# A change to a kernel

A Trainium2 kernel in raw Bass. Each change is traced through the code before it is run; then its result is given, and at the end why.

## The inputs

From the reference program:

~~~python
D_MODEL = 1024
BATCH = 1
SEQ = 128
DEPTH = 4
DEC_BATCH = 1
DEC_SEQ = 512
PAST_LEN = 128
GRID_W = 64
N_MIXERS = 3
N_HEADS = 16
N_KV_HEADS = 4
HEAD_DIM = D_MODEL // N_HEADS
Q_PER_KV = N_HEADS // N_KV_HEADS
QKV_DIM = (N_HEADS + 2 * N_KV_HEADS) * HEAD_DIM
WINDOW = 128
BLOCK = 128
ROPE_THETA = 10000.0
POOL_WINDOWS = (2, 4, 8, 16)
N_POOL_GROUPS = 4
POOL_GROUP_DIM = D_MODEL // N_POOL_GROUPS
N_FFT_GROUPS = 4
FFT_GROUP_DIM = D_MODEL // N_FFT_GROUPS
D_FF = ((8 * D_MODEL // 3 + 127) // 128) * 128
CONV_W = 3
EPS = 1e-6
NEG_INF = -1e30
N_ATTN_LAYERS = (DEPTH + 2) // 3
N_POOL_LAYERS = (DEPTH + 1) // 3
N_FFT_LAYERS = DEPTH // 3
kernel_name = 'hybrid_diffusion_prefix_trunk_step'
_drawn_inputs = setup_inputs
def setup_inputs(seed: int = 0) -> dict:
    key = jax.random.key(seed)
    ks = jax.random.split(key, 24)
    def nrm(k, shape, scale=1.0):
        return jax.random.normal(k, shape, jnp.float32) * scale
    cache_shape = (DEC_BATCH, N_ATTN_LAYERS, PAST_LEN, N_KV_HEADS, HEAD_DIM)
    return {
        'x_prompt': nrm(ks[0], (BATCH, SEQ, D_MODEL)),
        'x_sample': nrm(ks[1], (DEC_BATCH, DEC_SEQ, D_MODEL)),
        'cache_k': nrm(ks[2], cache_shape),
        'cache_v': nrm(ks[3], cache_shape),
        'c': nrm(ks[4], (DEC_BATCH, D_MODEL)),
        'c_ctx': nrm(ks[5], (D_MODEL,)),
        'norm_mix': 1.0 + nrm(ks[6], (DEPTH, D_MODEL), 0.1),
        'norm_ffn': 1.0 + nrm(ks[7], (DEPTH, D_MODEL), 0.1),
        'ada_w': nrm(ks[8], (DEPTH, D_MODEL, 6 * D_MODEL), 0.5 * D_MODEL ** -0.5),
        'ada_b': nrm(ks[9], (DEPTH, 6 * D_MODEL), 0.02),
        'attn_w_qkv': nrm(ks[10], (N_ATTN_LAYERS, D_MODEL, QKV_DIM), D_MODEL ** -0.5),
        'attn_q_norm': 1.0 + nrm(ks[11], (N_ATTN_LAYERS, HEAD_DIM), 0.1),
        'attn_k_norm': 1.0 + nrm(ks[12], (N_ATTN_LAYERS, HEAD_DIM), 0.1),
        'attn_sink': nrm(ks[13], (N_ATTN_LAYERS, N_HEADS)),
        'attn_w_o': nrm(ks[14], (N_ATTN_LAYERS, N_HEADS * HEAD_DIM, D_MODEL), (N_HEADS * HEAD_DIM) ** -0.5),
        'pool_w': nrm(ks[15], (N_POOL_LAYERS, N_POOL_GROUPS, POOL_GROUP_DIM, POOL_GROUP_DIM), POOL_GROUP_DIM ** -0.5),
        'pool_scale': 1.0 + nrm(ks[16], (N_POOL_LAYERS, D_MODEL), 0.1),
        'fnet_w': nrm(ks[17], (N_FFT_LAYERS, D_MODEL, D_MODEL), D_MODEL ** -0.5),
        'ffn_w_in': nrm(ks[18], (DEPTH, D_MODEL, 2 * D_FF), D_MODEL ** -0.5),
        'ffn_conv_w': nrm(ks[19], (DEPTH, CONV_W, 2 * D_FF), CONV_W ** -0.5),
        'ffn_conv_b': nrm(ks[20], (DEPTH, 2 * D_FF), 0.02),
        'ffn_w_out': nrm(ks[21], (DEPTH, D_FF, D_MODEL), D_FF ** -0.5),
    }
def setup_inputs(seed=0):
    import zlib
    import numpy as np
    out = dict(_drawn_inputs(seed))
    spreads = {}
    factors = {'cache_k': 3.174, 'attn_q_norm': 8.0, 'attn_sink': 8.0, 'ffn_conv_b': 5.079}
    for name, (base, spread) in spreads.items():
        noise = np.random.default_rng([zlib.crc32(name.encode()), seed]).standard_normal(out[name].shape)
        drawn = base * np.exp(spread * noise) if base else spread * noise
        out[name] = __import__('jax').numpy.asarray(drawn.astype(out[name].dtype))
    for name, factor in factors.items():
        out[name] = (out[name] * factor).astype(out[name].dtype)
    return out
~~~

## The kernel

This version passes the check below. Parts that the changes do not touch are left out, as marked.

~~~python
from contextlib import ExitStack
import numpy as np
import concourse.bass as bass
from concourse import mybir
F32 = mybir.dt.float32
F32R = mybir.dt.float32r
ALU = mybir.AluOpType
ACT = mybir.ActivationFunctionType
P = 128
D = 1024
KT = D // P
LAT, CTX = 512, 128
LAT0, CTX0 = 1, 514
NT = 644
NH = NT // 2
DEPTH = 4
KINDS = ("attn", "pool", "fnet", "attn")
HD = 64
NHEADS = 16
FF = 2816
FT = FF // P
HALF = FT // 2
AW = 256
NCH = 6 * D // AW
CT = AW // P
EPS = 1e-6
NEG = -1e30
WINDOWS = (2, 4, 8, 16)
REACH = 8
POOL_SPAN = [(max(P * b - REACH, 0), min(P * (b + 1) + REACH, LAT)) for b in range(LAT // P)]
POOL_AT = (0, P + REACH, P + REACH, 2 * P + 3 * REACH, 3 * P + 4 * REACH)
POOL_COLS = 4 * P + 4 * REACH
MIX_UNITS = {"attn": 20, "pool": 0, "fnet": 8}
FFN_UNITS = 2 * (2 * HALF + KT)
FIRST_CHUNKS = 2 * D // AW
# ... lines 36 to 39 left out
STREAMS = ((LAT0, LAT, 0), (CTX0, CTX, 1))
class Chain:
    def __init__(self, eng, sem):
        self.eng, self.sem, self.n, self.off = eng, sem, 0, 0
    def link(self, ins):
        self.n += 1
        ins.then_inc(self.sem, 1)
        self.eng.wait_ge(self.sem, self.n + self.off)
    def enter(self, i, per):
        self.off, self.start, self.per = i * per, self.n, per
    def leave(self, iterations):
        assert self.n - self.start == self.per
        self.off, self.n = 0, self.start + self.per * iterations
def build(nc, t):
    with ExitStack() as ctx:
        def sb(name, shape, dt=F32, stack=None):
            return (stack or ctx).enter_context(nc.sbuf_tensor(name, shape, dt))
        def sem(name):
            return ctx.enter_context(nc.semaphore(name))
# ... lines 59 to 72 left out
        pool_scale = sb("pool_scale", [P, KT, 2])
        pool_gate = sb("pool_gate", [P, KT, 2])
        conv = sb("conv", [P, DEPTH * 2 * FT, 4])
        head_gain = sb("head_gain", [P, 2, 2])
        sink = sb("sink", [P, 2, NHEADS])
        neg_sink = sb("neg_sink", [P, 2, NHEADS])
        ones = sb("ones", [P, 1])
        two_heads = sb("two_heads", [P, 2])
        ident = sb("ident", [P, P])
        pick = sb("pick", [P, 2])
        eps = sb("eps", [P, 1])
        u_pad = [sb(f"u_pad{s}", [P, NT + 2]) for s in range(2)]
        rstd = sb("rstd", [P, NT])
        rms = sb("rms", [P, 5, 2])
        inv_rms = sb("inv_rms", [P, 5, 2])
        with ExitStack() as a:
            sq = [sb(f"sq{s}", [P, NT], F32, a) for s in range(2)]
            sq_sum = sb("sq_sum", [P, NT], F32, a)
            inv_wide = sb("inv_wide", [P, 5, P], F32, a)
            sb("unused", [P, NT - 5 * P], F32, a)
            xn = [sb(f"xn{s}", [P, NT], F32, a) for s in range(2)]
        with ExitStack() as a:
            conv_out = [sb(f"conv_out{s}", [P, NT], F32, a) for s in range(2)]
            gate_act = sb("gate_act", [P, NT], F32, a)
            prod = sb("prod", [P, NT], F32, a)
            scaled = [sb(f"scaled{s}", [P, NT], F32, a) for s in range(2)]
        tmp_store = sb("tmp_store", [P, 6 * (NT + 12)])
        with ExitStack() as a:
            f_hi = sb("f_hi", [P, HALF, NT], F32R, a)
            f_lo = sb("f_lo", [P, HALF, NT], F32R, a)
        with ExitStack() as a:
            qkv = sb("qkv", [P, 12, NT], F32, a)
            v_tok = sb("v_tok", [P, 5, 256], F32, a)
            ck = sb("ck", [P, 2, P], F32, a)
            cv = sb("cv", [P, 256], F32, a)
            rope_cos = sb("rope_cos", [P, LAT], F32, a)
            rope_sin = sb("rope_sin", [P, LAT], F32, a)
            band = sb("band", [P, 512], F32, a)
            swapped = sb("swapped", [P, LAT], F32, a)
            prob = [[sb(f"prob{s}{hd}", [P, 512], F32, a) for hd in range(2)] for s in range(2)]
            probT = [[sb(f"probT{s}{hd}", [P, 512], F32, a) for hd in range(2)] for s in range(2)]
            stat = sb("stat", [P, 2, 2, 8], F32, a)
        with ExitStack() as a:
            z = [sb(f"z{s}", [P, 5 * P], F32, a) for s in range(2)]
            h_whole = sb("h_whole", [P, KT, NT], F32, a)
            sb("unused_pool", [P, 2 * HALF * NT + 16 - 10 * P - KT * NT], F32, a)
            pool_tab = sb("pool_tab", [P, 4, POOL_COLS], F32, a)
        with ExitStack() as a:
            tab_hi = sb("tab_hi", [P, 10, 512], F32R, a)
            tab_lo = sb("tab_lo", [P, 10, 512], F32R, a)
            ctx_tab = sb("ctx_tab", [P, 256], F32, a)
            sb("unused_fnet", [P, 768], F32, a)
            with ExitStack() as b:
                ab_hi = sb("ab_hi", [P, 4, 512], F32R, b)
                ab_lo = sb("ab_lo", [P, 4, 512], F32R, b)
                ab_ctx = sb("ab_ctx", [P, 512], F32, b)
            tab_raw = sb("tab_raw", [P, 10, 512], F32, a)
        stage_store = sb("stage_store", [P, 64 * 256 + 64])
        assert stage_store is not None and tmp_store is not None
        ps = ctx.enter_context(nc.psum_tensor("ps", [P, 8, 512], F32))
        INV_LAT, INV_CTX, ADA_ROWS, ADA_COLS = 4, 5, 6, 7
        SUMS = slice(256, 266)
# ... lines 135 to 153 left out
        qkv_out = sem("qkv_out")
# ... lines 155 to 172 left out
        v_turned = sem("v_turned")
        v_ready = sem("v_ready")
        s_done = sem("s_done")
        max_made = sem("max_made")
        exp_made = sem("exp_made")
        p_ready = sem("p_ready")
        t_done = sem("t_done")
        pt_made = sem("pt_made")
        o_done = sem("o_done")
        oh_made = sem("oh_made")
        ol_made = sem("ol_made")
        pool_in = sem("pool_in")
        w_pool_in = sem("w_pool_in")
# ... lines 186 to 197 left out
        dve_own = sem("dve_own")
        def wait_taken(eng, u):
            eng.wait_ge(taken[u % 2], u // 2 + 1)
        def sq_base(layer, second):
            return SQ0[layer] + (KT + (10 if KINDS[layer] == "attn" else 0) if second else 0)
        def low_base(layer, second):
            return KT * (2 * layer + second - (layer > 1 or (layer == 1 and second)))
        def rms_base(layer, second):
            return RMS0[layer] + (1 + (10 if KINDS[layer] == "attn" else 0) if second else 0)
        def last_update(layer, second, kk):
            return UNIT0[layer] + (MIX_UNITS[KINDS[layer]] if second else 0) - KT + kk
        def explicit(layer, second):
            return KINDS[layer] in ("pool", "fnet") and not second
        def halves(ap):
            return ap.rearrange("p (a b) -> p a b", a=2)
        def z_product(s):
            return ps[:].rearrange("p b n -> p (b n)")[:, (4 + 2 * s) * 512:(4 + 2 * s) * 512 + 5 * P]
        def product(s):
            return ps[:, 2 * s:2 * s + 2, 0:NH]
        units = []
        for layer, kind in enumerate(KINDS):
# ... lines 219 to 228 left out
        CONSTS = ((cond, "cond"), (ada_bias, "ada_bias"), (gains, "gains"), (pool_scale, "pool_scale"),
                  (pick, "pick"), (two_heads, "two_heads"), (ident, "ident"), (conv, "conv"),
                  (head_gain, "head_gain"), (sink, "sink"))
        JOINED = ((LAT0, CTX0 - LAT0, 0), (CTX0, CTX, 1))
        PADS = ((0, LAT0), (LAT0 + LAT, 1), (CTX0 + CTX, NT - CTX0 - CTX))
        N_SETUP = 5 + 2 * len(PADS)
        STAGE_IN = (5, 5, 5, 10)
        TOKEN_BLOCKS = [LAT0 + P * n for n in range(LAT // P)] + [CTX0]
        KEYS = ((128, 384), (0, 384), (0, 384), (0, 256), (128, 256))
        BLOCKS = ((1, 2, 3), (0, 1, 2, 3), (0, 1, 2, 3), (0, 1, 3), (1,))
        WORK = [(nb, tile) for nb in range(5) for tile in range(KT)]
        block = ctx.enter_context(nc.Block())
        @block.sync
        def _(sp):
            def load_unit(u, par, k, src):
                if not isinstance(u, int) or u >= 2:
                    sp.wait_ge(lo_made, u - 1)
                sp.dma_start(w_raw[par][:, 0:k, :], src).then_inc(raw_in[par], 16)
            def load_units(u0, n):
                for u in range(u0, u0 + n):
                    k, arr, row = units[u]
                    load_unit(u, u % 2, k, arr[row].rearrange("p (k c) -> p k c", k=k))
            def load_chunk(c, par, src):
                if not isinstance(c, int) or c >= 2:
                    sp.wait_ge(ada_mm, c - 1)
                sp.dma_start(ada_w[par][:], src).then_inc(ada_in[par], 16)
            def chunk_rows(c):
                return t["ada_w"][c].rearrange("p (k c) -> p k c", k=KT)
            def looped(arr, k, row):
                return arr[bass.ds(row, 1)].rearrange("a p (k c) -> p (a k) c", k=k)
# ... lines 259 to 266 left out
            for layer, kind in enumerate(KINDS):
# ... lines 268 to 284 left out
                if kind == "attn":
                    sp.wait_ge(qk_ready, 10 * (a + 1))
                    sp.wait_ge(qkv_out, 12 * (a + 1))
                    sp.dma_start(t["new_k"][a], qkv[:, K0:K0 + 2, CTX0:CTX0 + CTX]).then_inc(out_sent, 16)
                    sp.dma_start(t["new_v"][a], qkv[:, V0:V0 + 2, CTX0:CTX0 + CTX]).then_inc(out_sent, 16)
# ... lines 290 to 324 left out
        def _(pool):
            pool.memset(ones[:], 1.0).then_inc(setup_done, 1)
            pool.memset(eps[:], EPS).then_inc(setup_done, 1)
            pool.sem_inc(conv_done, 2)
            pool.sem_inc(prod_made, 1)
            pool.sem_inc(fl_made, 1)
            for s in range(2):
                pool.memset(u_pad[s][:], 0.0).then_inc(setup_done, 1)
            pool.memset(rstd[:], 1.0).then_inc(setup_done, 1)
            for hx in (h_hi, h_lo):
                for a0, n in PADS:
                    pool.memset(hx[:, :, a0:a0 + n].bitcast(F32), 0.0).then_inc(setup_done, 1)
            for layer in range(DEPTH):
                for second in (False, True):
                    m = 2 * layer + second
                    for kk in range(1, KT):
                        pool.wait_ge(sq_made, sq_base(layer, second) + kk + 1)
                        if kk > 1:
                            pool.wait_ge(sq_added, (KT - 1) * m + kk - 1)
                        pool.tensor_tensor(sq_sum[:], sq_sum[:], sq[kk % 2][:], ALU.add).then_inc(sq_added, 1)
        @block.tensor
        def _(pe):
            def unit(u, par, k, rhs, ready=None, prior=None, middle=None):
                pe.wait_ge(lo_made, u + 1)
                if prior is None or not isinstance(prior, int) or prior > 0:
                    pe.wait_ge(taken[par], prior)
                for kk in range(k):
                    if middle and kk == k // 2:
                        middle()
                    if ready:
                        ready(kk)
                    b_hi, b_lo = rhs(kk)
                    for n, (w, b) in enumerate(((w_hi, b_hi), (w_hi, b_lo), (w_lo, b_hi))):
                        for hf in range(2):
                            mm = pe.matmul(ps[:, 2 * par + hf, 0:NH], w[par][:, kk, :],
                                           b[:, hf * NH:(hf + 1) * NH],
                                           start=(kk == 0 and n == 0), stop=(kk == k - 1 and n == 2))
                mm.then_inc(unit_done, 1)
            def h_tiles(kk):
                return h_hi[:, kk, :], h_lo[:, kk, :]
            def f_tiles(kk):
                return f_hi[:, kk, :], f_lo[:, kk, :]
            def unit_pair(u, layer, second):
                def tile(s, kk):
                    if kk == 0:
                        pe.wait_ge(lo_made, u + s + 1)
# ... lines 371 to 390 left out
            def block_sums(src, sel, cols):
                for tb in range(5):
                    at = TOKEN_BLOCKS[tb]
                    c0 = SUMS.start + 2 * tb
                    mm = pe.matmul(ps[:, INV_CTX, c0:c0 + cols], src[:, at:at + P], sel, start=True, stop=True)
                return mm
            def turn_back(r):
                pe.wait_ge(inv_made, r + 1)
                for tb in range(5):
                    out = ps[:, INV_LAT, tb * P:(tb + 1) * P] if tb < 4 else ps[:, INV_CTX, 0:P]
                    mm = pe.transpose(out, inv_wide[:, tb, :], ident[:])
                mm.then_inc(inv_turned, 1)
            def sum_squares(layer, second):
                m = 2 * layer + second
                pe.wait_ge(sq_added, (KT - 1) * (m + 1))
                if m:
                    pe.wait_ge(rstd_made, m)
                if second and KINDS[layer] == "attn":
                    pe.wait_ge(ol_made, 40 * (layer // 3 + 1))
                block_sums(sq_sum, ones[:], 1).then_inc(sum_done, 1)
            def sum_heads(layer, i):
                a = layer // 3
                pe.wait_ge(sq_made, SQ0[layer] + KT + i + 1)
                pe.wait_ge(rstd_made, 2 * layer + 1)
                if i:
                    pe.wait_ge(qk_normed, 10 * a + i)
                block_sums(sq[i % 2], two_heads[:], 2).then_inc(heads_summed, 1)
            def turn_heads(layer, i):
                turn_back(RMS0[layer] + 1 + i)
            def ada_multiply(c, par, turn):
                pe.wait_ge(ada_in[par], turn * 16 + 16)
                if not isinstance(c, int) or c >= 1:
                    pe.wait_ge(ada_row, c)
                for r in range(2):
                    for j in range(4):
                        mm = pe.matmul(ps[32 * j:32 * j + 32, ADA_ROWS, 0:AW], cond_act[:, 4 * r + j, :],
                                       ada_w[par][:, 4 * r + j, :], start=(r == 0), stop=(r == 1),
                                       skip_group_check=True)
                mm.then_inc(ada_mm, 1)
            def ada_turn(c):
                pe.wait_ge(ada_row, c + 1)
                if not isinstance(c, int) or c >= 1:
                    pe.wait_ge(ada_done, c)
                for n in range(CT):
                    mm = pe.matmul(ps[:, ADA_COLS, 2 * n:2 * n + 2], ada_rows[:, n * P:(n + 1) * P], pick[:],
                                   start=True, stop=True)
                mm.then_inc(ada_col, 1)
# ... lines 438 to 445 left out
            for layer, kind in enumerate(KINDS):
                u0 = UNIT0[layer]
                def first_layers_chunk(n):
                    c = FIRST_CHUNKS + n
                    if layer == 0 and c < NCH:
                        ada_multiply(c, c % 2, c // 2)
                    if layer == 0 and n and c - 1 < NCH:
                        ada_turn(c - 1)
# ... lines 454 to 456 left out
                if kind == "attn":
# ... lines 458 to 483 left out
                    w0 = 40 * a
                    def scores(w):
                        nb, tile = WORK[w - w0]
                        ga = tile // 4
                        if w - w0 >= 2:
                            pe.wait_ge(max_made, 2 * (w - 1))
                        pe.wait_ge(qk_ready, 10 * a + tile + 3)
                        for hd in range(2):
                            rows = slice(HD * hd, HD * hd + HD)
                            q = qkv[rows, Q0 + tile, TOKEN_BLOCKS[nb]:TOKEN_BLOCKS[nb] + P]
                            out = ps[:, 2 * (w % 2) + hd, :]
                            lo, hi = KEYS[nb]
                            first = TOKEN_BLOCKS[nb] + lo - P
                            mm = pe.matmul(out[:, lo:hi], q, qkv[rows, K0 + ga, first:first + hi - lo],
                                           start=True, stop=True)
                            if nb < 4:
                                mm = pe.matmul(out[:, 384:512], q, ck[rows, ga, :], start=True, stop=True)
                            mm.then_inc(s_done, 1)
                    def turn(w):
                        nb, _ = WORK[w - w0]
                        for hd in range(2):
                            pe.wait_ge(p_ready, 2 * w + hd + 1)
                            if w == w0:
                                pe.wait_ge(qk_normed, 10 * (a + 1))
                            if w - w0 >= 1:
                                pe.wait_ge(pt_made, 2 * (w - 1) + hd + 1)
                            for b in BLOCKS[nb]:
                                mm = pe.transpose(ps[:, 4 + hd, b * P:(b + 1) * P],
                                                  prob[w % 2][hd][:, b * P:(b + 1) * P], ident[:])
                            mm.then_inc(t_done, 1)
                    def values(w):
                        nb, tile = WORK[w - w0]
                        ga = tile // 4
                        if w - w0 >= 2:
                            pe.wait_ge(ol_made, w - 1)
                        pe.wait_ge(pt_made, 2 * w + 2)
                        for b in BLOCKS[nb]:
                            for hd in range(2):
                                kv = slice(HD * (2 * ga + hd), HD * (2 * ga + hd + 1))
                                v = cv[:, kv] if b == 3 else v_tok[:, nb - 1 + b, kv]
                                mm = pe.matmul(ps[HD * hd:HD * hd + HD, 6 + w % 2, 0:P], v,
                                               probT[w % 2][hd][:, b * P:(b + 1) * P],
                                               start=(b == BLOCKS[nb][0]), stop=(b == BLOCKS[nb][-1]))
                        mm.then_inc(o_done, 1)
                    for w in range(w0, w0 + 42):
                        if w < w0 + 40:
                            scores(w)
                        if w - w0 >= 2:
                            values(w - 2)
                        if 1 <= w - w0 <= 40:
                            turn(w - 1)
                    pe.wait_ge(ol_made, 40 * (a + 1))
                    for n in range(12, 20):
# ... lines 537 to 646 left out
                    def gated(kk):
                        pe.wait_ge(fl_made, fl0 + kk + 2)
# ... lines 649 to 657 left out
        def _(act):
            def split_hi(u, par, k, turn):
                if not isinstance(u, int) or u >= 2:
                    act.wait_ge(unit_done, u - 1)
                act.wait_ge(raw_in[par], turn * 16 + 16)
                act.activation(w_hi[par][:, 0:k, :], w_raw[par][:, 0:k, :], ACT.Copy).then_inc(hi_made, 1)
            def split_next(u):
                if u + 2 < len(units):
                    split_hi(u + 2, u % 2, units[u + 2][0], (u + 2) // 2)
            def square_free(layer, second, kk):
                m = 2 * layer + second
                if kk == 0:
                    if m:
                        act.wait_ge(sum_done, m)
                elif kk >= 3:
                    act.wait_ge(sq_added, (KT - 1) * m + kk - 2)
                elif m:
                    act.wait_ge(sq_added, (KT - 1) * m)
                    if second and KINDS[layer] == "attn":
                        act.wait_ge(heads_summed, 10 * (layer // 3 + 1))
            def square(kk, src):
                dst = sq_sum if kk == 0 else sq[kk % 2]
                act.activation(dst[:], src, ACT.Square).then_inc(sq_made, 1)
            def square_tile(layer, second, kk):
                if layer == 0 and not second:
                    act.wait_ge(x_in, 16)
                elif KINDS[layer] == "pool" and second:
                    act.wait_ge(pool_taken, kk + 1)
                else:
                    wait_taken(act, last_update(layer, second, kk))
                square_free(layer, second, kk)
                square(kk, x[:, kk, :])
            def root(i, done, used, scale, cols):
                act.wait_ge(done, used)
                if i:
                    act.wait_ge(inv_made, i)
                act.activation(rms[:, :, 0:cols],
                               ps[:, INV_CTX, SUMS].rearrange("p (b c) -> p b c", c=2)[:, :, 0:cols], ACT.Sqrt,
                               bias=eps[:, 0:1], scale=scale).then_inc(rms_made, 1)
            def gained(layer, second, tiles):
                m = 2 * layer + second
                shift = 24 if second else 0
                for kk in tiles:
                    if kk == 0:
                        act.wait_ge(gain_made, m + 1)
                        act.activation(h_hi[:, :, SH0:NT], mods[layer % 2][:, shift:shift + KT, :], ACT.Copy)
                    for at, n, cnd in STREAMS:
                        op = act.activation(h_hi[:, kk, at:at + n], x[:, kk, at:at + n], ACT.Identity,
                                            scale=gain_now[:, kk, cnd:cnd + 1])
                    op.then_inc(hh_made, 1)
            def norm(layer, second, first=0):
                m = 2 * layer + second
                if not explicit(layer, second):
                    gained(layer, second, range(first, KT))
                root(rms_base(layer, second), sum_done, m + 1, 1.0 / D, 1)
            def shifted(layer, tiles):
                md = mods[layer % 2]
                for kk in tiles:
                    act.wait_ge(xn_made, KT * (layer - 1) + kk + 1)
                    for at, n, cnd in STREAMS:
                        dst = h_whole if KINDS[layer] == "pool" else h_hi
                        op = act.activation(dst[:, kk, at:at + n], xn[kk % 2][:, at:at + n], ACT.Identity,
                                            bias=md[:, kk, cnd:cnd + 1])
                    op.then_inc(hh_made, 1)
            def high_tables(rows):
                for n in rows:
                    act.wait_ge(tab_in[0 if n < 4 else 1], 16)
                    act.activation(tab_hi[:, n, :], tab_raw[:, (n + 6) % 10, :], ACT.Copy).then_inc(tabh_made, 1)
# ... lines 726 to 732 left out
            for layer, kind in enumerate(KINDS):
                u0 = UNIT0[layer]
                norm(layer, False, 1 if layer and not explicit(layer, False) else 0)
                if kind == "attn":
                    a = layer // 3
                    for n in range(12):
                        i = n - K0
                        if i >= 1:
                            root(RMS0[layer] + i, heads_summed, 10 * a + i, 1.0 / HD, 2)
                        split_next(u0 + n)
                        wait_taken(act, u0 + n)
# ... lines 744 to 747 left out
                        for at, nn, cnd in JOINED:
                            src, bias = scaled[n % 2][:, at:at + nn], scaled[n % 2][:, SH0 + cnd:SH0 + cnd + 1]
                            if i >= 0:
                                op = act.activation(sq[i % 2][:, at:at + nn], src, ACT.Square, bias=bias)
                                if cnd:
                                    op.then_inc(sq_made, 1)
                            op = act.activation(qkv[:, n, at:at + nn], src, ACT.Identity, bias=bias)
                        op.then_inc(qkv_out, 1)
                    root(RMS0[layer] + 10, heads_summed, 10 * (a + 1), 1.0 / HD, 2)
                    w0 = 40 * a
                    def exps(w):
                        nb, tile = WORK[w - w0]
                        ga, r = tile // 4, tile % 4
                        lo, hi = KEYS[nb]
                        hi = 512 if nb < 4 else hi
                        for hd in range(2):
                            head = 8 * ga + 4 * hd + r
                            st = stat[:, w % 2, hd, :]
                            act.wait_ge(max_made, 2 * w + hd + 1)
                            act.activation(prob[w % 2][hd][:, lo:hi], prob[w % 2][hd][:, lo:hi], ACT.Exp,
                                           bias=st[:, 1:2], scale=HD ** -0.5, accum_out=st[:, 2:3])
                            act.activation(st[:, 3:4], sink[:, a, head:head + 1], ACT.Exp,
                                           bias=st[:, 1:2]).then_inc(exp_made, 1)
                    def turned(w):
                        nb, _ = WORK[w - w0]
                        b0, b1 = BLOCKS[nb][0] * P, (BLOCKS[nb][-1] + 1) * P
                        if w - w0 >= 2:
                            act.wait_ge(o_done, w - 1)
                        for hd in range(2):
                            act.wait_ge(t_done, 2 * w + hd + 1)
                            act.activation(probT[w % 2][hd][:, b0:b1], ps[:, 4 + hd, b0:b1],
                                           ACT.Copy).then_inc(pt_made, 1)
                    def out_hi(w):
                        nb, tile = WORK[w - w0]
                        act.wait_ge(o_done, w + 1)
                        act.activation(h_hi[:, tile, TOKEN_BLOCKS[nb]:TOKEN_BLOCKS[nb] + P],
                                       ps[:, 6 + w % 2, 0:P], ACT.Copy).then_inc(oh_made, 1)
                    for w in range(w0, w0 + 42):
                        if w < w0 + 40:
                            exps(w)
                        if w - w0 >= 2:
                            out_hi(w - 2)
                        if 1 <= w - w0 <= 40:
                            turned(w - 1)
                if kind == "pool":
# ... lines 793 to 883 left out
        def _(dve):
            own = Chain(dve, dve_own)
            def split_lo(u, par, k):
                dve.wait_ge(hi_made, u + 1)
                dve.tensor_tensor(w_lo[par][:, 0:k, :], w_raw[par][:, 0:k, :], w_hi[par][:, 0:k, :].bitcast(F32),
                                  ALU.subtract).then_inc(lo_made, 1)
            def split_next(u):
                if u + 2 < len(units):
                    split_lo(u + 2, u % 2, units[u + 2][0])
            def ada_copy(c):
                dve.wait_ge(ada_mm, c + 1)
                if not isinstance(c, int) or c >= 1:
                    dve.wait_ge(ada_col, c)
                dve.tensor_copy(ada_rows[:], ps[:, ADA_ROWS, 0:AW]).then_inc(ada_row, 1)
            def ada_add(c, layer, tile):
                dve.wait_ge(ada_col, c + 1)
                cols = ps[:, ADA_COLS, 0:2 * CT].rearrange("p (n c) -> p n c", c=2)
                if isinstance(tile, int):
                    sl = slice(tile, tile + CT)
                    dve.tensor_tensor(mods[layer % 2][:, sl, :], cols, ada_bias[:, layer, sl, :],
                                      ALU.add).then_inc(ada_done, 1)
                else:
                    dve.tensor_tensor(mods[layer % 2][:, bass.ds(tile, CT), :], cols,
                                      ada_bias[:, layer, bass.ds(tile, CT), :], ALU.add).then_inc(ada_done, 1)
            def invert(r, cols):
                dve.wait_ge(rms_made, r + 1)
                if r:
                    dve.wait_ge(inv_turned, r)
                dve.reciprocal(inv_rms[:, :, 0:cols], rms[:, :, 0:cols]).then_inc(inv_small, 1)
                dve.wait_ge(inv_small, r + 1)
                dve.tensor_copy(inv_wide[:].rearrange("p b (c n) -> p b c n", c=cols),
                                inv_rms[:, :, 0:cols].unsqueeze(3).broadcast_to((P, 5, cols, P // cols))
                                ).then_inc(inv_made, 1)
            def gain(layer, second):
                m = 2 * layer + second
                md = mods[layer % 2]
                dve.wait_ge(ada_done, NCH * (layer + 1) if m else FIRST_CHUNKS)
                sc = 32 if second else 8
                dve.scalar_tensor_tensor(gain_now[:], md[:, sc:sc + KT, :], 1.0,
                                         gains[:, layer, int(second), :, :], ALU.add, ALU.mult).then_inc(gain_made, 1)
                dve.wait_ge(gain_made, m + 1)
                if KINDS[layer] == "pool" and not second:
                    own.link(dve.tensor_tensor(pool_gate[:], md[:, 16:16 + KT, :], pool_scale[:], ALU.mult))
# ... lines 927 to 954 left out
            def normed_tiles(layer, tiles):
# ... lines 956 to 969 left out
                for kk in tiles:
                    dve.wait_ge(hh_made, base + kk + 1)
                    dve.wait_ge(xn_made, KT * (layer - 1) + kk + 1)
                    for at, n, cnd in STREAMS:
                        op = dve.scalar_tensor_tensor(h_lo[:, kk, at:at + n], xn[kk % 2][:, at:at + n],
                                                      md[:, kk, cnd:cnd + 1],
                                                      h_hi[:, kk, at:at + n].bitcast(F32), ALU.add, ALU.subtract)
                    op.then_inc(hl_made, 1)
            def rescale(u, par):
                dve.wait_ge(unit_done, u + 1)
                dve.tensor_tensor(halves(scaled[par][:]), product(par), halves(rstd[:]),
                                  ALU.mult).then_inc(taken[par], 1)
            def update(u, par, o, gate):
                dve.wait_ge(unit_done, u + 1)
                for at, n, bank, col, cnd in ((1, NH - 1, 0, 1, 0), (NH, LAT + 1 - NH, 1, 0, 0),
                                              (CTX0, CTX, 1, CTX0 - NH, 1)):
                    if isinstance(o, int):
                        xt, gt = x[:, o, at:at + n], gate[:, o, cnd:cnd + 1]
                    else:
                        xt = x[:, bass.ds(o, 1), at:at + n].rearrange("p a n -> p (a n)")
                        gt = gate[:, bass.ds(o, 1), cnd]
                    op = dve.scalar_tensor_tensor(xt, ps[:, 2 * par + bank, col:col + n], gt, xt,
                                                  ALU.mult, ALU.add)
                op.then_inc(taken[par], 1)
            dve.wait_ge(const_in, 16 * len(CONSTS))
            own.link(dve.tensor_scalar(neg_sink[:], sink[:], -1.0, None, ALU.mult))
            for u in range(2):
                split_lo(u, u, units[u][0])
            for c in range(FIRST_CHUNKS):
                ada_copy(c)
                if c:
                    ada_add(c - 1, 0, CT * (c - 1))
            ada_add(FIRST_CHUNKS - 1, 0, CT * (FIRST_CHUNKS - 1))
            for layer, kind in enumerate(KINDS):
                u0 = UNIT0[layer]
                def split_tables(rows):
                    for n in rows:
                        dve.wait_ge(tabh_made, n + 1)
                        dve.tensor_tensor(tab_lo[:, n, :], tab_raw[:, (n + 6) % 10, :], tab_hi[:, n, :].bitcast(F32),
                                          ALU.subtract).then_inc(tabl_made, 1)
                if kind == "fnet":
                    split_tables(range(4))
                norm(layer, False, 1 if layer and not explicit(layer, False) else 0)
                if kind in ("pool", "fnet"):
                    normed_tiles(layer, (0, 1))
# ... lines 1015 to 1018 left out
                if kind == "attn":
# ... lines 1020 to 1022 left out
                    def rotate(i):
                        n = K0 + i
                        dve.wait_ge(inv_turned, r0 + i + 1)
                        dve.wait_ge(qkv_out, 12 * a + n + 1)
                        lat = qkv[:, n, LAT0:LAT0 + LAT]
                        which = 0 if n >= Q0 else 1
# ... lines 1029 to 1036 left out
                        own.link(dve.tensor_tensor(lat, lat, rope_cos[:], ALU.mult))
                        dve.tensor_tensor(lat, lat, swapped[:], ALU.add).then_inc(qk_ready, 1)
                    for n in range(12):
                        if n >= 2:
                            dve.wait_ge(qkv_out, 12 * a + n - 1)
                        if n >= 3:
                            invert(r0 + n - 3, 2)
# ... lines 1044 to 1059 left out
                    rotate(9)
                    w0 = 40 * a
                    def masked(w):
                        nb, tile = WORK[w - w0]
                        ga, r = tile // 4, tile % 4
                        lo, hi = KEYS[nb]
                        hi = 512 if nb < 4 else hi
                        if w - w0 >= 2:
                            dve.wait_ge(t_done, 2 * (w - 1))
                        for hd in range(2):
                            dve.wait_ge(s_done, 2 * w + hd + 1)
                            st = stat[:, w % 2, hd, :]
                            own.link(dve.tensor_tensor_reduce(
                                out=prob[w % 2][hd][:, lo:hi], in0=ps[:, 2 * (w % 2) + hd, lo:hi],
                                in1=band[:, lo:hi], scale=1.0, scalar=-3e38, op0=ALU.add, op1=ALU.max,
                                accum_out=st[:, 0:1]))
                            head = 8 * ga + 4 * hd + r
                            dve.tensor_scalar(st[:, 1:2], st[:, 0:1], -(HD ** -0.5), neg_sink[:, a, head:head + 1],
                                              ALU.mult, ALU.min).then_inc(max_made, 1)
                    def normed(w):
                        nb, _ = WORK[w - w0]
                        lo, hi = KEYS[nb]
                        hi = 512 if nb < 4 else hi
                        dve.wait_ge(exp_made, 2 * w + 2)
                        st = stat[:, w % 2, :, :]
                        own.link(dve.tensor_tensor(st[:, :, 4:5], st[:, :, 2:3], st[:, :, 3:4], ALU.add))
                        own.link(dve.reciprocal(st[:, :, 5:6], st[:, :, 4:5]))
                        for hd in range(2):
                            dve.tensor_scalar(prob[w % 2][hd][:, lo:hi], prob[w % 2][hd][:, lo:hi],
                                              st[:, hd, 5:6], None, ALU.mult).then_inc(p_ready, 1)
                    def out_lo(w):
                        nb, tile = WORK[w - w0]
                        cols = slice(TOKEN_BLOCKS[nb], TOKEN_BLOCKS[nb] + P)
                        dve.wait_ge(oh_made, w + 1)
                        dve.tensor_tensor(h_lo[:, tile, cols], ps[:, 6 + w % 2, 0:P],
                                          h_hi[:, tile, cols].bitcast(F32), ALU.subtract).then_inc(ol_made, 1)
                    for w in range(w0, w0 + 43):
                        if 1 <= w - w0 <= 40:
                            normed(w - 1)
                        if w < w0 + 40:
                            masked(w)
                        if w - w0 >= 3:
                            out_lo(w - 3)
                    for n in range(12, 20):
                        if n == 19:
                            gain(layer, True)
                        update(u0 + n, n % 2, n - 12, gate)
# ... lines 1107 to 1151 left out
                if kind == "attn":
                    dve.wait_ge(out_sent, 32 * (layer // 3 + 1))
                def up_step(u, par, v, pair, tile, k_next, c=None, c_tile=None, c_end=None, c_end_tile=None):
                    isint = isinstance(v, int)
                    cw = (lambda n: conv[:, v, n:n + 1]) if isint else (lambda n: conv[:, bass.ds(v, 1), n])
# ... lines 1157 to 1161 left out
                    dve.scalar_tensor_tensor(conv_out[par][:], u_pad[par][:, 2:NT + 2], cw(2), conv_out[par][:],
                                             ALU.mult, ALU.add).then_inc(conv_done, 1)
                    if par == 0:
                        if c is not None:
                            ada_copy(c)
                    else:
                        dve.wait_ge(silu_made, pair + 1)
                        dve.wait_ge(conv_done, v + 3)
                        dve.wait_ge(fl_made, pair + 1)
                        dve.tensor_tensor(prod[:], gate_act[:], conv_out[1][:], ALU.mult).then_inc(prod_made, 1)
                        dve.wait_ge(prod_made, pair + 2)
                        if isint:
# ... lines 1174 to 1256 left out
def lay_out(i):
    def token_columns(lat, ctx_rows):
        out = np.zeros((P, KT, NT), np.float32)
        for rows, at in ((lat, LAT0), (ctx_rows, CTX0)):
            out[:, :, at:at + len(rows)] = rows.T.reshape(KT, P, len(rows)).transpose(1, 0, 2)
        return out
    def unit_rows(w, k):
        lead = w.shape[:-2]
        n = w.shape[-1] // P
        w = w.reshape(lead + (k, P, n, P))
        w = np.moveaxis(w, (-2, -3), (len(lead), len(lead) + 1))
        return w.reshape(-1, P, k * P)
    def column(v):
        v = v.reshape(v.shape[:-1] + (-1, P))
        return np.moveaxis(v, -1, 0)
    def twice(v):
        return np.repeat(v[..., None], 2, -1)
# ... lines 1274 to 1283 left out
    head_gain = np.stack([np.tile(i["attn_q_norm"], (1, 2)), np.tile(i["attn_k_norm"], (1, 2))], -1)
# ... lines 1285 to 1305 left out
def kernel(**inputs):
# ... lines 1307 to 1312 left out
    t = {k[3:]: nc.dram_tensor(k, v.shape, F32, kind="ExternalInput").ap() for k, v in arrays.items()}
    for name, shape in (("y", (P, KT, NT)), ("new_k", (2, P, 2, CTX)), ("new_v", (2, P, 2, CTX))):
        t[name] = nc.dram_tensor(f"out_{name}", shape, F32, kind="ExternalOutput").ap()
# ... lines 1316 to 1322 left out
~~~

## The check

Each version is built for the chip and then run in the instruction-level simulator with its race detector on. The run must end, and the outputs must be finite and agree with the reference within bounds. A version can fail by a data race, a semaphore race, a deadlock, NaN or inf, wrong values, a read of memory that it has not written, or a refusal by the build. The simulator fills memory that was never written with NaN and refuses most reads of bytes that still belong to an earlier tile.

## Change 1, to the kernel above

~~~diff
--- before.py
+++ after.py
@@ -76,6 +76,7 @@
         head_gain = sb("head_gain", [P, 2, 2])
         sink = sb("sink", [P, 2, NHEADS])
         neg_sink = sb("neg_sink", [P, 2, NHEADS])
+        sink_col = sb("sink_col", [P, 2, NHEADS])
         ones = sb("ones", [P, 1])
         two_heads = sb("two_heads", [P, 2])
         ident = sb("ident", [P, P])
@@ -96,6 +97,9 @@
             gate_act = sb("gate_act", [P, NT], F32, a)
             prod = sb("prod", [P, NT], F32, a)
             scaled = [sb(f"scaled{s}", [P, NT], F32, a) for s in range(2)]
+        with ExitStack() as a:
+            sb("unused_attn", [P, 4 * (NT + 4)], F32, a)
+            third_prob = sb("prob2", [P, 2, 516], F32, a)
         tmp_store = sb("tmp_store", [P, 6 * (NT + 12)])
         with ExitStack() as a:
             f_hi = sb("f_hi", [P, HALF, NT], F32R, a)
@@ -109,8 +113,9 @@
             rope_sin = sb("rope_sin", [P, LAT], F32, a)
             band = sb("band", [P, 512], F32, a)
             swapped = sb("swapped", [P, LAT], F32, a)
-            prob = [[sb(f"prob{s}{hd}", [P, 512], F32, a) for hd in range(2)] for s in range(2)]
+            prob = [sb(f"prob{s}", [P, 2, 516], F32, a) for s in range(2)]
             probT = [[sb(f"probT{s}{hd}", [P, 512], F32, a) for hd in range(2)] for s in range(2)]
+            prob.append(third_prob)
             stat = sb("stat", [P, 2, 2, 8], F32, a)
         with ExitStack() as a:
             z = [sb(f"z{s}", [P, 5 * P], F32, a) for s in range(2)]
@@ -176,6 +181,8 @@
         max_made = sem("max_made")
         exp_made = sem("exp_made")
         p_ready = sem("p_ready")
+        sink_scaled = sem("sink_scaled")
+        sink_put = sem("sink_put")
         t_done = sem("t_done")
         pt_made = sem("pt_made")
         o_done = sem("o_done")
@@ -342,6 +349,21 @@
                         if kk > 1:
                             pool.wait_ge(sq_added, (KT - 1) * m + kk - 1)
                         pool.tensor_tensor(sq_sum[:], sq_sum[:], sq[kk % 2][:], ALU.add).then_inc(sq_added, 1)
+                    if KINDS[layer] == "attn" and not second:
+                        a = layer // 3
+                        w0 = 40 * a
+                        pool.wait_ge(sink_scaled, 1)
+                        pool.wait_ge(qkv_out, 12 * (a + 1))
+                        for w in range(w0, w0 + 40):
+                            nb, tile = WORK[w - w0]
+                            end = KEYS[nb][1] if nb == 4 else 512
+                            head = 8 * (tile // 4) + tile % 4
+                            if w - w0 >= 3:
+                                pool.wait_ge(exp_made, 2 * (w - 2))
+                            if nb == 4:
+                                pool.wait_ge(t_done, 2 * (w - 2))
+                            pool.tensor_copy(prob[w % 3][:, :, end:end + 1].rearrange("p h c -> p (h c)"),
+                                             sink_col[:, a, head:head + 5:4]).then_inc(sink_put, 1)
         @block.tensor
         def _(pe):
             def unit(u, par, k, rhs, ready=None, prior=None, middle=None):
@@ -509,7 +531,7 @@
                                 pe.wait_ge(pt_made, 2 * (w - 1) + hd + 1)
                             for b in BLOCKS[nb]:
                                 mm = pe.transpose(ps[:, 4 + hd, b * P:(b + 1) * P],
-                                                  prob[w % 2][hd][:, b * P:(b + 1) * P], ident[:])
+                                                  prob[w % 3][:, hd, b * P:(b + 1) * P], ident[:])
                             mm.then_inc(t_done, 1)
                     def values(w):
                         nb, tile = WORK[w - w0]
@@ -525,9 +547,10 @@
                                                probT[w % 2][hd][:, b * P:(b + 1) * P],
                                                start=(b == BLOCKS[nb][0]), stop=(b == BLOCKS[nb][-1]))
                         mm.then_inc(o_done, 1)
+                    scores(w0)
                     for w in range(w0, w0 + 42):
-                        if w < w0 + 40:
-                            scores(w)
+                        if w + 1 < w0 + 40:
+                            scores(w + 1)
                         if w - w0 >= 2:
                             values(w - 2)
                         if 1 <= w - w0 <= 40:
@@ -756,18 +779,16 @@
                     root(RMS0[layer] + 10, heads_summed, 10 * (a + 1), 1.0 / HD, 2)
                     w0 = 40 * a
                     def exps(w):
-                        nb, tile = WORK[w - w0]
-                        ga, r = tile // 4, tile % 4
+                        nb, _ = WORK[w - w0]
                         lo, hi = KEYS[nb]
                         hi = 512 if nb < 4 else hi
+                        act.wait_ge(sink_put, w + 1)
                         for hd in range(2):
-                            head = 8 * ga + 4 * hd + r
                             st = stat[:, w % 2, hd, :]
                             act.wait_ge(max_made, 2 * w + hd + 1)
-                            act.activation(prob[w % 2][hd][:, lo:hi], prob[w % 2][hd][:, lo:hi], ACT.Exp,
-                                           bias=st[:, 1:2], scale=HD ** -0.5, accum_out=st[:, 2:3])
-                            act.activation(st[:, 3:4], sink[:, a, head:head + 1], ACT.Exp,
-                                           bias=st[:, 1:2]).then_inc(exp_made, 1)
+                            act.activation(prob[w % 3][:, hd, lo:hi + 1], prob[w % 3][:, hd, lo:hi + 1], ACT.Exp,
+                                           bias=st[:, 1:2], scale=HD ** -0.5,
+                                           accum_out=st[:, 2:3]).then_inc(exp_made, 1)
                     def turned(w):
                         nb, _ = WORK[w - w0]
                         b0, b1 = BLOCKS[nb][0] * P, (BLOCKS[nb][-1] + 1) * P
@@ -993,6 +1014,7 @@
                 op.then_inc(taken[par], 1)
             dve.wait_ge(const_in, 16 * len(CONSTS))
             own.link(dve.tensor_scalar(neg_sink[:], sink[:], -1.0, None, ALU.mult))
+            dve.tensor_scalar(sink_col[:], sink[:], HD ** 0.5, None, ALU.mult).then_inc(sink_scaled, 1)
             for u in range(2):
                 split_lo(u, u, units[u][0])
             for c in range(FIRST_CHUNKS):
@@ -1064,13 +1086,13 @@
                         ga, r = tile // 4, tile % 4
                         lo, hi = KEYS[nb]
                         hi = 512 if nb < 4 else hi
-                        if w - w0 >= 2:
-                            dve.wait_ge(t_done, 2 * (w - 1))
+                        if w - w0 >= 3:
+                            dve.wait_ge(t_done, 2 * (w - 2))
                         for hd in range(2):
                             dve.wait_ge(s_done, 2 * w + hd + 1)
                             st = stat[:, w % 2, hd, :]
                             own.link(dve.tensor_tensor_reduce(
-                                out=prob[w % 2][hd][:, lo:hi], in0=ps[:, 2 * (w % 2) + hd, lo:hi],
+                                out=prob[w % 3][:, hd, lo:hi], in0=ps[:, 2 * (w % 2) + hd, lo:hi],
                                 in1=band[:, lo:hi], scale=1.0, scalar=-3e38, op0=ALU.add, op1=ALU.max,
                                 accum_out=st[:, 0:1]))
                             head = 8 * ga + 4 * hd + r
@@ -1082,10 +1104,9 @@
                         hi = 512 if nb < 4 else hi
                         dve.wait_ge(exp_made, 2 * w + 2)
                         st = stat[:, w % 2, :, :]
-                        own.link(dve.tensor_tensor(st[:, :, 4:5], st[:, :, 2:3], st[:, :, 3:4], ALU.add))
-                        own.link(dve.reciprocal(st[:, :, 5:6], st[:, :, 4:5]))
+                        own.link(dve.reciprocal(st[:, :, 5:6], st[:, :, 2:3]))
                         for hd in range(2):
-                            dve.tensor_scalar(prob[w % 2][hd][:, lo:hi], prob[w % 2][hd][:, lo:hi],
+                            dve.tensor_scalar(prob[w % 3][:, hd, lo:hi], prob[w % 3][:, hd, lo:hi],
                                               st[:, hd, 5:6], None, ALU.mult).then_inc(p_ready, 1)
                     def out_lo(w):
                         nb, tile = WORK[w - w0]
@@ -1094,10 +1115,10 @@
                         dve.tensor_tensor(h_lo[:, tile, cols], ps[:, 6 + w % 2, 0:P],
                                           h_hi[:, tile, cols].bitcast(F32), ALU.subtract).then_inc(ol_made, 1)
                     for w in range(w0, w0 + 43):
+                        if w < w0 + 40:
+                            masked(w)
                         if 1 <= w - w0 <= 40:
                             normed(w - 1)
-                        if w < w0 + 40:
-                            masked(w)
                         if w - w0 >= 3:
                             out_lo(w - 3)
                     for n in range(12, 20):
~~~

### Trace

1. The hunks, in order.
 - `sink_col` [P,2,16] is added, 128 bytes per partition.
 - A new stack holds `unused_attn` (4*648 floats) and `prob2` [P,2,516] in the bytes that `tmp_store` later covers.
 - `prob0` and `prob1` become [P,2,516], and the third buffer is appended.
 - Semaphores `sink_scaled` and `sink_put` are added.
 - Pool copies two sink values per work item into column `end` of `prob[w % 3]`.
 - PE `turn` reads `prob[w % 3]`, and `scores` runs one item earlier.
 - ACT `exps` reads `lo:hi + 1` in one Exp per head and drops the separate sink Exp.
 - DVE makes `sink_col`. `masked` waits on `t_done` for w-3, `normed` loses the add, and `masked(w)` precedes `normed(w-1)`.

2. Layout of the temporary region. A 644-float tensor is 2576 bytes. The constant `NT + 4` fits rounding to 2592 bytes, which is 648 floats. `scaled0` then starts at 2592 and `scaled1` at 3240. `prob2` covers 2592..3624, inside `tmp_store` of 3936 floats. It overlays `scaled` and `xn`, while `inv_wide` (1944..2584), `sq` and `sq_sum` stay clear.

3. Layout of the stage region. `qkv` 7728, `v_tok` 1280, `ck`+`cv` 512 and four 512-float tensors reach 11568. Two `prob` of 1032 reach 13632, `probT` reaches 15680 and `stat` 15712. `stage_store` has 16448. `probT` and `stat` move by 16 floats only. `pool_tab` (14184..16360) overlapped them before and still does. The SBUF total cannot be formed with lines 59 to 72 left out; the growth is 128 bytes.

4. Does anything still use `scaled` when `prob2` is first written? In layer 0 the first write is DVE `masked(2)` or Pool's put for w=2. ACT reads `scaled` and increments `qkv_out` after it. Pool waits `qkv_out, 12 * (a + 1)`. DVE runs `rotate(9)` first, where `dve.wait_ge(qkv_out, 12 * a + n + 1)` with n = K0+9 = 11 gives 12 (K0=2, as `SQ0` counting and the 12 tiles imply). Layer 3 gives 24 on both. After attention, `scaled` is rewritten by DVE in the FFN, behind `out_lo(39)`, whose `oh_made` follows `o_done` and so all the transposes. The overlay is ordered at both ends.

5. Are prob0/prob1 free in layer 3 for Pool's unguarded puts w=40, 41, 42 (slots 1, 2, 0)? Their bytes lay under `f_hi`, `f_lo` and `tab_raw`. `qkv_out` at 24 follows layer 3's matmuls, which PE issues after the last reads of those tensors and completes in order. That closes it.

6. Slot reuse inside a layer. `masked(w)` for w>=3 waits `t_done, 2 * (w - 2)`: at w=3 that is 2, both heads of turn(0); at w=20, 36, turns 0..17; at w=39, 74, turns 0..36. In layer 3, w=43 waits 82, turns 0..40. Each count names exactly the previous user w-3.

7. Pool's column. For nb<4 it is 512, which only `exps` reads; `exp_made, 2 * (w - 2)` covers exps(w-3). For nb=4 it is 256, inside the `lo:hi` of w-3 for w=32..34. There DVE `normed(w-3)` also rewrites column 256. `pool.wait_ge(t_done, 2 * (w - 2))` at w=32 gives 60, turns 0..29, and turn(29) waited on both `p_ready` increments of 29. DVE `masked(32)` writes 128:256, so the bytes are disjoint.

8. Is every byte of the Exp written? For nb=0, `masked` writes 128:512 and Pool column 512; the Exp reads 128:513. For nb=4 they are 128:256 and 256, read as 128:257. `act.wait_ge(sink_put, w + 1)` and `max_made` stand before it. For nb=3, `masked` reads PSUM 256:384, which this item's matmuls do not write. Banks and order of bank writes are unchanged, so the bytes are the same ones left from nb=2.

9. Values. `sink_col` is sink*8; the Exp scale is 1/8, so the term is exp(sink + bias), as the old instruction gave, and it enters `accum_out`. Heads: `head:head + 5:4` for tile 7 is 11:16:4, that is 11 and 15, matching `8 * ga + 4 * hd + r`. `sink_scaled` orders DVE's write before Pool's read.

10. Does `stat`, still two deep, survive three prob slots? DVE order is masked(w-1), normed(w-2), masked(w), normed(w-1). normed(w-2) waited `exp_made` 2(w-1), so exps(w-2) has read `st[:, 1:2]` before masked(w) overwrites it. exps(w) writes `st[:, 2:3]` after `max_made` of w, behind the linked reciprocal of w-2. The remaining reciprocal is linked before the multiply that reads it. The Trainium skill's VectorE page says a same-engine read-after-write needs its semaphore, and both such pairs have one.

11. PSUM. scores(w+1) waits `max_made` 2w: at w=1, scores(2) waits 2, masked(0) complete, so banks 0 and 1 are free. At w=38, scores(39) waits 76, masked(37), banks 2 and 3. DVE reads the other pair meanwhile. scores(w0) and scores(w0+1) keep their earlier place. Banks 4..7 keep their `pt_made`, `ol_made` and `o_done` waits. The skill's PSUM page asks for guards by bank, and these guard by bank.

12. Can the new order deadlock? masked(w) needs turn(w-3), in PE trip w-2. Before it stand scores(w-1), needing masked(w-3), and values(w-4), needing turned(w-4) in ACT trip w-3. turn(w-3) needs normed(w-3), in DVE trip w-2. All precede DVE trip w. Trip 41: PE skips scores and runs values(39); DVE trip 42 runs out_lo(39). Pool's put(w) needs exps(w-3), plus turn(w-3) for nb=4, neither behind exps(w). Pool's second-norm sums come after attention, so its loop blocks nobody.

13. Semaphores and operands. `exp_made` still gets two per item, so `2 * w + 2` holds. `sink_put` is raised by Pool alone to 40 and then 80. Pool's copy is SBUF to SBUF in F32, and no operand is in PSUM. The column view `"p h c -> p (h c)"` merges step 516 with a dimension of size one, giving [P,2] against [P,2]; nothing printed shows the merge being refused.

14. Weighing. No race, missing write, cycle or wrong value emerged. The riskiest new access is Pool's write of column 256 in the nb=4 items, closed by `pool.wait_ge(t_done, 2 * (w - 2))`. Some doubt stays on the strided column view at build time. The forecast is a pass.

Verdict before the run: it passes the check (chance of passing: 87 in 100).

### Result

The version passed the check. It also gave the right result on a Trainium2 chip.

## Why change 1 passed

A near version failed with a data race:

~~~text
RaceCondition: Single-core race (core 0)
READ(prob2) without proper synchronization with prior op WRITE(prob2) which is Pool instruction #56, but this READ is only synchronized with Pool instructions through #53.
Prior Instruction I-1148 :  PL TensorCopy wait:S[exp_made]>=60 out=[dt.float32@prob2_set+256:[[1032, 128], [516, 2]]] in=[dt.float32@sink_col_set:[[32, 128], [4, 2]]]  update:S[sink_put]++1
[cut]
~~~

From that version to this one:

~~~diff
--- before.py
+++ after.py
@@ -361,4 +361,6 @@
                             if w - w0 >= 3:
                                 pool.wait_ge(exp_made, 2 * (w - 2))
+                            if nb == 4:
+                                pool.wait_ge(t_done, 2 * (w - 2))
                             pool.tensor_copy(prob[w % 3][:, :, end:end + 1].rearrange("p h c -> p (h c)"),
                                              sink_col[:, a, head:head + 5:4]).then_inc(sink_put, 1)
~~~

The tightest place is Pool's sink write into column 256 for the context items (w=32 to 39). At w=32, 33 and 34 the slot's previous users, 29, 30 and 31, have nb=3. There `normed` runs `prob[w % 3][:, hd, lo:hi]` with `lo:hi` = 0:512, so it reads and rewrites column 256. The wait `exp_made, 2 * (w - 2)` shows only that ACT's Exp is done, and DVE's multiply comes after that Exp.

`pool.wait_ge(t_done, 2 * (w - 2))` closes the gap. At w=32 it waits for 60; turn(29) supplies the last two of these and itself waits for `p_ready` 60, which normed(29) raises.

The near version lacks only that wait. Its message fits: `exp_made>=60` is w=32, slot 2 is `prob2`, and the offset is +256. The reader is not named, but by the printed code only normed(29) fits: `exp_made` 60 covers the Exp, the nb=3 transposes take blocks 0, 1 and 3 and never touch column 256, and a reader synchronised through Pool #53, three before #56, fits the put for w=29.

The deciding rule comes from the code and the message: a semaphore raised by one reader does not cover a later reader on another engine. For w=35 to 39 the previous item's multiply covers 128:256 only, and for nb<4 the sink sits in column 512, outside it.

The trace in hindsight. The forecast was right. Step 7 decided it: it names `normed(w-3)` as the toucher of column 256 and follows 60 through `t_done` to `p_ready`.

Step 5 has one false detail: "Their bytes lay under `f_hi`". `f_hi` holds 7084 floats (about 7088 padded), while prob0/prob1 span 11568..13632, under `f_lo` and `tab_raw`, and also under `ab_hi` and `ab_lo` (from 11264), which the step leaves out.

Step 13's doubt about the column view is settled: the message prints `[[1032, 128], [516, 2]]`. Step 4 took K0=2 without its printed definition and rested on left-out FFN lines. Step 8's stale PSUM columns 256:384 depend on the contents of `band`, which are not printed; the pass shows only that the result stays within bounds.

To carry over. When another engine gains a write into a reused buffer, list every toucher of those exact bytes in the slot's previous item, for each range shape. Check that the awaited semaphore follows the last toucher, not just the middle stage.
